# A change to a kernel

A Trainium2 kernel in Tile for eight cores. Each change is traced through the code before it is run; then its result is given, and at the end why.

## The inputs

From the reference program:

~~~python
D_MODEL = 1024
BATCH = 1
SEQ = 1024
DEPTH = 1
CONV_CH = D_MODEL // 2
CONV_WIDTH = 31
DA_HEADS = 4
DA_HEAD_DIM = 64
DA_V_DIM = 2 * DA_HEAD_DIM
ATTN_W = DA_HEADS * DA_V_DIM
N_BRANCH = 2
COL_CONV = 2 * CONV_CH
COL_Q = DA_HEADS * 2 * DA_HEAD_DIM
COL_K = DA_HEADS * 2 * DA_HEAD_DIM
COL_V = ATTN_W
COL_GATE = N_BRANCH * D_MODEL
IN_COLS = COL_CONV + COL_Q + COL_K + COL_V + COL_GATE
N_GROUPS = 4
EXPERTS_PER_GROUP = 8
N_EXPERTS = N_GROUPS * EXPERTS_PER_GROUP
TOP_K_IN_GROUP = 2
D_EXPERT = D_MODEL // 2
Q_BLOCK = 128
ROW_BLOCK = 128
EPS = 1e-6
kernel_name = "hybrid_conv_diffattn_hmoe_block"
_drawn_inputs = setup_float32
def setup_float32(seed: int = 0) -> dict:
    key = jax.random.key(0)
    ks = jax.random.split(key, 26)
    f32 = jnp.float32
    def nrm(k, shape, scale):
        return jax.random.normal(k, shape, f32) * scale
    L, D, C = DEPTH, D_MODEL, CONV_CH
    return {
        "x": nrm(ks[0], (BATCH, SEQ, D), 1.0),
        "attn_norm_g": 1.0 + nrm(ks[1], (L, D), 0.05),
        "w_in": nrm(ks[2], (L, D, IN_COLS), D ** -0.5),
        "conv_dw_w": nrm(ks[3], (L, CONV_WIDTH, C), CONV_WIDTH ** -0.5),
        "conv_dw_b": nrm(ks[4], (L, C), 0.02),
        "conv_ln_g": 1.0 + nrm(ks[5], (L, C), 0.05),
        "conv_ln_b": nrm(ks[6], (L, C), 0.02),
        "w_conv_out": nrm(ks[7], (L, C, D), C ** -0.5),
        "q_norm_g": 1.0 + nrm(ks[8], (L, DA_HEAD_DIM), 0.05),
        "k_norm_g": 1.0 + nrm(ks[9], (L, DA_HEAD_DIM), 0.05),
        "lambda_q1": nrm(ks[10], (L, DA_HEAD_DIM), 0.1),
        "lambda_k1": nrm(ks[11], (L, DA_HEAD_DIM), 0.1),
        "lambda_q2": nrm(ks[12], (L, DA_HEAD_DIM), 0.1),
        "lambda_k2": nrm(ks[13], (L, DA_HEAD_DIM), 0.1),
        "subln_g": 1.0 + nrm(ks[14], (L, DA_V_DIM), 0.05),
        "w_attn_out": nrm(ks[15], (L, ATTN_W, D), ATTN_W ** -0.5),
        "w_out": nrm(ks[16], (L, D, D), D ** -0.5),
        "ffn_norm_g": 1.0 + nrm(ks[17], (L, D), 0.05),
        "w_router_group": nrm(ks[18], (L, D, N_GROUPS), D ** -0.5),
        "b_router_group": nrm(ks[19], (L, N_GROUPS), 0.01),
        "w_router_expert": nrm(ks[20], (L, D, N_EXPERTS), D ** -0.5),
        "b_router_expert": nrm(ks[21], (L, N_EXPERTS), 0.01),
        "w_gate_e": nrm(ks[22], (L, N_EXPERTS, D, D_EXPERT), D ** -0.5),
        "w_up_e": nrm(ks[23], (L, N_EXPERTS, D, D_EXPERT), D ** -0.5),
        "w_down_e": nrm(ks[24], (L, N_EXPERTS, D_EXPERT, D), D_EXPERT ** -0.5),
    }
def setup_float32(seed=0):
    import zlib
    import numpy as np
    out = dict(_drawn_inputs(seed))
    spreads = {}
    factors = {'conv_ln_b': 3.378, 'lambda_q1': 4.68, 'b_router_group': 5.086, 'b_router_expert': 4.785}
    for name, (base, spread) in spreads.items():
        noise = np.random.default_rng([zlib.crc32(name.encode()), seed]).standard_normal(out[name].shape)
        drawn = base * np.exp(spread * noise) if base else spread * noise
        out[name] = __import__('jax').numpy.asarray(drawn.astype(out[name].dtype))
    for name, factor in factors.items():
        out[name] = (out[name] * factor).astype(out[name].dtype)
    return out
def setup_inputs():
    return {k: jnp.asarray(v).astype(jnp.bfloat16) for k, v in setup_float32(0).items()}
~~~

## The kernel

This version passes the check below.

~~~python
from contextlib import ExitStack
import concourse.bass as bass
from concourse import mybir
from concourse.masks import make_identity
BF = mybir.dt.bfloat16
F32 = mybir.dt.float32
I32 = mybir.dt.int32
U32 = mybir.dt.uint32
A = mybir.ActivationFunctionType
OP = mybir.AluOpType
AX = mybir.AxisListType
ET = mybir.EngineType
G8 = [list(range(8))]
EPS = 1e-6
NB = 8
def input_shard_spec():
    e = ("core_a", "core_b", "hbm")
    return {
        "w_gate_e": (None, e, None, None),
        "w_up_e": (None, e, None, None),
        "w_down_e": (None, e, None, None),
        "conv_dw_w": (None, None, e),
        "conv_dw_b": (None, e),
    }
def kernel(tc, ins, outs):
    nc = tc.nc
    pid = nc.sync.partition_id()
    V, S, PE, PL = nc.vector, nc.scalar, nc.tensor, nc.gpsimd
    with (
        tc.sbuf_pool(name="const", bufs=1) as cp,
        tc.sbuf_pool(name="big", bufs=1) as bp,
        tc.sbuf_pool(name="wts", bufs=1) as wp,
        tc.sbuf_pool(name="work", bufs=2) as wk,
        tc.psum_pool(name="ps", bufs=1) as pp,
        tc.tile_pool(name="dram", bufs=1, space=bass.MemoryType.DRAM) as dp,
        tc.manual_schedule(engines={ET.PE, ET.Activation, ET.DVE, ET.Pool, ET.SP}),
    ):
        def bank(shape, tag, bufs, dt=F32):
            return pp.tile(shape, dt, name="ps_" + tag, tag=tag, bufs=bufs)
        ident = cp.tile([128, 128], BF, name="ident")
        make_identity(nc, ident[:])
        ones = cp.tile([128, 128], BF, name="ones")
        V.memset(ones[:], 1.0)
        tri = cp.tile([128, 128], BF, name="tri")
        PL.affine_select(out=tri[:], in_=ones[:], pattern=[[1, 128]], compare_op=OP.is_ge,
                         fill=0.0, base=0, channel_multiplier=-1)
        stri = cp.tile([128, 128], BF, name="stri")
        PL.affine_select(out=stri[:], in_=ones[:], pattern=[[1, 128]], compare_op=OP.is_ge,
                         fill=0.0, base=-1, channel_multiplier=-1)
        negh = cp.tile([128, 16], F32, name="negh")
        V.memset(negh[:], -0.5)
        iota1 = cp.tile([128, 128], F32, name="iota1")
        PL.iota(iota1[:], [[1, 128]], base=1, channel_multiplier=0, allow_small_or_imprecise_dtypes=True)
        iota1b = cp.tile([128, 128], BF, name="iota1b")
        V.tensor_copy(iota1b[:], iota1[:])
        pcol = cp.tile([128, 1], F32, name="pcol")
        PL.iota(pcol[:], [[0, 1]], base=0, channel_multiplier=1, allow_small_or_imprecise_dtypes=True)
        w_in = ins["w_in"][0]
        xin = ins["x"][0]
        xs = [bp.tile([128, 1024], BF, name=f"x{b}", offset=b * 2048) for b in range(NB)]
        wall = bp.tile([128, 8, 384], BF, name="wall", offset=32768)
        wgt = bp.tile([128, 8, 256], BF, name="wgt", offset=38912)
        def wcol(off, n):
            return w_in[:, bass.ds(off, n)].rearrange("(k p) f -> p k f", p=128)
        def ldx(b):
            nc.sync.dma_start(out=xs[b][:], in_=xin[b * 128:(b + 1) * 128, :])
        rowa = cp.tile([8, 128], BF, name="rowa")
        S.dma_start(out=rowa[:], in_=ins["attn_norm_g"][0].rearrange("(k p) -> k p", p=128))
        rows = cp.tile([32, 128], BF, name="rows")
        V.memset(rows[:], 0.0)
        cw = cp.tile([32, 128], BF, name="cw")
        V.memset(cw[:], 0.0)
        ldx(0)
        ldx(1)
        nc.sync.dma_start(out=wall[:, :, 0:64], in_=wcol(1024 + pid * 64, 64))
        nc.sync.dma_start(out=wall[:, :, 64:128], in_=wcol(1536 + pid * 64, 64))
        nc.sync.dma_start(out=wall[:, :, 320:384], in_=wcol(512 + pid * 64, 64))
        nc.sync.dma_start(out=wall[:, :, 128:192], in_=wcol(pid * 64, 64))
        nc.sync.dma_start(out=wall[:, :, 192:320], in_=wcol(2048 + (pid // 2) * 128, 128))
        for b in range(2, 8):
            ldx(b)
        bc = cp.tile([128, 6, 64], BF, name="bc")
        dwb = cp.tile([128, 64], BF, name="dwb")
        br = cp.tile([128, 40], BF, name="br")
        V.memset(br[:, 4:8], -1e30)
        for i, n in enumerate(["q_norm_g", "k_norm_g"]):
            PL.dma_start(out=bc[:, i, :], in_=ins[n][0].partition_broadcast(128))
        PL.dma_start(out=cw[0:31, 0:64], in_=ins["conv_dw_w"][0])
        PL.dma_start(out=cw[1:31, 64:128], in_=ins["conv_dw_w"][0, 0:30, :])
        lng = wp.tile([128, 512], BF, name="lng")
        lnb = wp.tile([128, 512], BF, name="lnb")
        def late_loads():
            PL.dma_start(out=dwb[:], in_=ins["conv_dw_b"][0].partition_broadcast(128))
            PL.dma_start(out=rows[8:16, :], in_=ins["ffn_norm_g"][0].rearrange("(k p) -> k p", p=128))
            PL.dma_start(out=lng[:], in_=ins["conv_ln_g"][0].partition_broadcast(128))
            PL.dma_start(out=lnb[:], in_=ins["conv_ln_b"][0].partition_broadcast(128))
            PL.dma_start(out=rows[24:25, :], in_=ins["subln_g"][:, :])
            for i, n in enumerate(["lambda_q1", "lambda_k1", "lambda_q2", "lambda_k2"]):
                PL.dma_start(out=bc[:, 2 + i, :], in_=ins[n][0].partition_broadcast(128))
            PL.dma_start(out=br[:, 0:4], in_=ins["b_router_group"][0].partition_broadcast(128))
            PL.dma_start(out=br[:, 8:40], in_=ins["b_router_expert"][0].partition_broadcast(128))
        nc.sync.dma_start(out=wgt[:], in_=wcol(2560 + pid * 256, 256))
        xo = wp.tile([128, 1024], BF, name="xo")
        nc.sync.dma_start(out=xo[:], in_=xin[bass.ds(pid * 128, 128), :])
        wco = bp.tile([128, 4, 1024], BF, name="wco", offset=98304)
        nc.sync.dma_start(out=wco[:], in_=ins["w_conv_out"][0].rearrange("(k p) f -> p k f", p=128))
        wao = bp.tile([128, 4, 1024], BF, name="wao", offset=106496)
        nc.sync.dma_start(out=wao[:], in_=ins["w_attn_out"][0].rearrange("(k p) f -> p k f", p=128))
        wout = bp.tile([128, 8, 1024], BF, name="wout", offset=114688)
        nc.sync.dma_start(out=wout[:], in_=ins["w_out"][0].rearrange("(k p) f -> p k f", p=128))
        wr = wp.tile([128, 8, 40], BF, name="wr")
        PL.memset(wr[:, :, 4:8], 0.0)
        nc.sync.dma_start(out=wr[:, :, 0:4], in_=ins["w_router_group"][0].rearrange("(k p) f -> p k f", p=128))
        nc.sync.dma_start(out=wr[:, :, 8:40], in_=ins["w_router_expert"][0].rearrange("(k p) f -> p k f", p=128))
        GO = {0: (48, 56, 64), 1: (72, 80, 88), 2: (40, 32, 24), 3: (0, 8, 16)}
        weg, weu, wed = {}, {}, {}
        yd = [dp.tile([1152, 512], BF, name=f"yd{hf}") for hf in range(2)]
        def ld_e(w, e, gate=True):
            o = GO[e][w] * 1024
            if w < 2:
                t = (weg, weu)[w][e] = bp.tile([128, 8, 512], BF, name=f"w{w}e{e}", offset=o)
                src = ins[("w_gate_e", "w_up_e")[w]][0, e]
            else:
                t = wed[e] = bp.tile([128, 4, 1024], BF, name=f"w{w}e{e}", offset=o)
                src = ins["w_down_e"][0, e]
            if gate:
                V.memset(t[0:1, 0, 0:1], 0.0)
            nc.sync.dma_start(out=t[:], in_=src.rearrange("(k p) f -> p k f", p=128))
        def ld_z(hf):
            nc.sync.dma_start(out=yd[hf][0:1024, :].rearrange("(b p) f -> p b f", p=128),
                              in_=zero[:].unsqueeze(1).to_broadcast([128, 8, 512]))
        def rsq(out, ssq, n, scale):
            t = wk.tile([128, n], F32, name="rsq_t", tag=f"rsq{n}")
            PL.tensor_scalar(out=t[:], in0=ssq, scalar1=scale, scalar2=EPS, op0=OP.mult, op1=OP.add)
            PL.tensor_tensor(out=out, in0=t[:], in1=negh[:, 0:n], op=OP.pow)
        gat = cp.tile([128, 8], F32, name="gat")
        pt = bank([128, 8], "t", 2, BF)
        PE.transpose(pt[:], rowa[:], ident[0:8, 0:8])
        V.tensor_copy(gat[:], pt[:])
        def late_consts():
            pt = bank([128, 32], "t", 2, BF)
            PE.transpose(pt[:], rows[:], ident[0:32, 0:32])
            V.tensor_copy(gcol[:], pt[:])
            V.tensor_scalar_mul(subg[:], gcol[:, 24:25], 0.8)
        gcol = cp.tile([128, 32], F32, name="gcol")
        wrf = wp.tile([128, 8, 40], F32, name="wrf")
        identf = cp.tile([128, 128], F32, name="identf")
        vals = wp.tile([128, 8, 2, 4, 2], BF, name="vals")
        def wr_consts():
            late_consts()
            for k in range(8):
                V.tensor_scalar_mul(wrf[:, k, :], wr[:, k, :], gcol[:, 8 + k:9 + k])
            V.tensor_copy(identf[:], ident[:])
            V.tensor_copy(vals[:, :, 0, :, 0], pcol[:].unsqueeze(2).to_broadcast([128, 8, 4]))
            for b in range(8):
                V.memset(vals[:, b, 1, :, 0], 128.0 * (b + 1))
        def lam_consts():
            V.tensor_tensor(out=lp[:], in0=bc[:, 2:6:2, :], in1=bc[:, 3:6:2, :], op=OP.mult)
            V.tensor_reduce(out=ls[:], in_=lp[:], axis=AX.X, op=OP.add)
            S.activation(le[:], ls[:], A.Exp)
            V.tensor_tensor(out=nlam[:], in0=le[:, 1:2], in1=le[:, 0:1], op=OP.subtract)
            V.tensor_scalar_add(nlam[:], nlam[:], -0.2)
        subg = cp.tile([128, 1], F32, name="subg")
        cwt = cp.tile([128, 32], F32, name="cwt")
        wd = cp.tile([128, 16, 64], BF, name="wd")
        id2 = cp.tile([128, 64], BF, name="id2")
        def conv_consts():
            pt2 = bank([128, 32], "t", 2, BF)
            PE.transpose(pt2[:], cw[:], ident[0:32, 0:32])
            V.tensor_copy(cwt[:], pt2[:])
            V.tensor_copy(id2[0:64, :], ident[0:64, 0:64])
            V.tensor_copy(id2[64:128, :], ident[64:128, 64:128])
            for i in range(16):
                j = 30 - 2 * i
                V.tensor_scalar(out=wd[:, i, :], in0=id2[:], scalar1=cwt[:, j:j + 1], scalar2=0.5,
                                op0=OP.mult, op1=OP.mult)
        gqk = cp.tile([128, 64], F32, name="gqk")
        gqe = cp.tile([128, 64], F32, name="gqe")
        gmax = cp.tile([128, 1], F32, name="gmax")
        nbound = cp.tile([128, 1], F32, name="nbound")
        def qk_consts():
            V.scalar_tensor_tensor(out=gqk[:], in0=bc[:, 0, :], scalar=0.125, in1=bc[:, 1, :], op0=OP.mult, op1=OP.mult)
            V.tensor_scalar_mul(gqe[:], gqk[:], EPS ** -0.5)
            V.tensor_reduce(out=gmax[:], in_=gqk[:], axis=AX.X, op=OP.max, apply_absolute_value=True)
            V.tensor_scalar_mul(nbound[:], gmax[:], -64.0)
        lp = cp.tile([128, 2, 64], F32, name="lp")
        ls = cp.tile([128, 2], F32, name="ls")
        le = cp.tile([128, 2], F32, name="le")
        nlam = cp.tile([128, 1], F32, name="nlam")
        hT = bp.tile([128, 8, 1024], BF, name="hT", offset=16384)
        qkT = wp.tile([64, NB, 2, 128], BF, name="qkT", tag="tqk")
        va = wp.tile([128, NB, 193], BF, name="va", tag="tva")
        V.memset(va[:, :, 192:193], 1.0)
        y2 = wp.tile([128, 33 + 1024], BF, name="y2", tag="ty")
        V.memset(y2[:, 0:33], 0.0)
        osend = bp.tile([128, NB, 128], F32, name="osend", offset=0)
        csend = wp.tile([128, NB, 64], BF, name="csend")
        gsend = bp.tile([128, NB, 256], BF, name="gsend", offset=43008)
        ssx = cp.tile([128, 8], F32, name="ssx")
        msx = cp.tile([128, 8], F32, name="msx")
        rx = cp.tile([128, 8], F32, name="rx")
        ssq = cp.tile([128, 16], F32, name="ssq")
        rqk = cp.tile([128, 16], F32, name="rqk")
        cps = bank([128, NB, 64], "c", 1)
        pj = {}
        prs = {}
        ths = {}
        def st_t(b):
            p = bank([128, 8, 128], "t", 2, BF)
            for k in range(8):
                PE.transpose(p[:, k, :], xs[b][:, k * 128:(k + 1) * 128], ident[:])
            V.tensor_tensor(out=hT[:, :, b * 128:(b + 1) * 128], in0=p[:],
                            in1=gat[:].unsqueeze(2).to_broadcast([128, 8, 128]), op=OP.mult)
            junk = wk.tile([128, 1024], BF, name="junk", tag="ba")
            c = slice(b, b + 1)
            S.activation(junk[:], xs[b][:], A.Square, scale=0.03125, accum_out=ssx[:, c])
            PL.tensor_scalar(out=msx[:, c], in0=ssx[:, c], scalar1=EPS, scalar2=None, op0=OP.add)
            PL.tensor_tensor(out=rx[:, c], in0=msx[:, c], in1=negh[:, 0:1], op=OP.pow)
        def st_p(b):
            p = bank([128, 384], "m", 2)
            pj[b] = p
            for k in range(8):
                PE.matmul(p[:], hT[:, k, b * 128:(b + 1) * 128], wall[:, k, :], start=(k == 0), stop=(k == 7))
            sq = wk.tile([128, 128], BF, name="sq")
            for i in range(2):
                S.activation(sq[:, i * 64:(i + 1) * 64], p[:, i * 64:(i + 1) * 64], A.Square, scale=0.125 * EPS ** -0.5,
                             accum_out=ssq[:, 2 * b + i:2 * b + i + 1])
            c = slice(2 * b, 2 * b + 2)
            t = wk.tile([128, 2], F32, name="tqk")
            PL.tensor_scalar(out=t[:], in0=ssq[:, c], scalar1=msx[:, b:b + 1], scalar2=None, op0=OP.add)
            PL.tensor_tensor(out=rqk[:, c], in0=t[:], in1=negh[:, 0:2], op=OP.pow)
            th = wk.tile([128, 64], BF, name="th")
            S.activation(th[:], p[:, 320:384], A.Tanh, scale=rx[:, b:b + 1])
            S.mul(va[:, b, 0:192], p[:, 128:320], rx[:, b:b + 1])
            ths[b] = th
        def st_c(b):
            p = pj.pop(b)
            th = ths.pop(b)
            yy = wk.tile([128, 2, 64], BF, name="yy")
            V.scalar_tensor_tensor(out=yy[:], in0=th[:].unsqueeze(1).to_broadcast([128, 2, 64]), scalar=1.0,
                                   in1=va[:, b, 0:64].unsqueeze(1).to_broadcast([128, 2, 64]), op0=OP.add, op1=OP.mult)
            qk = wk.tile([128, 2, 64], BF, name="qk")
            V.scalar_tensor_tensor(out=qk[:, 0, :], in0=p[:, 0:64], scalar=rqk[:, 2 * b:2 * b + 1], in1=gqe[:],
                                   op0=OP.mult, op1=OP.mult)
            V.tensor_scalar(out=qk[:, 1, :], in0=p[:, 64:128], scalar1=rqk[:, 2 * b + 1:2 * b + 2],
                            scalar2=EPS ** -0.5, op0=OP.mult, op1=OP.mult)
            p2 = bank([128, 3, 128], "t", 2, BF)
            PE.transpose(p2[:, 2, :], yy[:].rearrange("p a c -> p (a c)"), ident[:])
            PE.transpose(p2[0:64, 0, :], qk[:, 0, :], ident[:])
            PE.transpose(p2[0:64, 1, :], qk[:, 1, :], ident[:])
            V.tensor_copy(qkT[:, b, :, :], p2[0:64, 0:2, :])
            V.tensor_copy(y2[0:64, 32 + b * 128:160 + b * 128], p2[0:64, 2, :])
            V.tensor_copy(y2[64:128, 33 + b * 128:161 + b * 128], p2[64:128, 2, :])
        def st_s(b):
            pr = wk.tile([128, NB, 128], BF, name="pr", tag="pr")
            prs[b] = pr
            for g in range(0, b + 1, 4):
                n = min(4, b + 1 - g)
                s = bank([128, 4, 128], "s", 2)
                for j in range(n):
                    PE.matmul(s[:, j, :], qkT[:, g + j, 1, :], qkT[:, b, 0, :], start=True, stop=True)
                S.activation(pr[:, g:g + n, :], s[:, 0:n, :], A.Exp, bias=nbound[:])
            V.tensor_tensor(out=pr[:, b, :], in0=pr[:, b, :], in1=tri[:], op=OP.mult)
        def st_o(b):
            pr = prs.pop(b)
            o = bank([128, 129], "o", 1)
            for kb in range(b + 1):
                PE.matmul(o[:], pr[:, kb, :], va[:, kb, 64:193], start=(kb == 0), stop=(kb == b))
            rl = wk.tile([128, 1], F32, name="rl")
            V.reciprocal(rl[:], o[:, 128:129])
            V.tensor_scalar_mul(osend[:, b, :], o[:, 0:128], rl[:])
        def st_v(b):
            for i in range(16):
                c0 = 32 + b * 128 - 2 * i
                PE.matmul(cps[:, b, :], y2[:, c0:c0 + 128], wd[:, i, :], start=(i == 0), stop=(i == 15),
                          skip_group_check=True)
        def st_g(b):
            p = bank([128, 256], "m", 2)
            for k in range(8):
                PE.matmul(p[:], hT[:, k, b * 128:(b + 1) * 128], wgt[:, k, :], start=(k == 0), stop=(k == 7))
            S.activation(gsend[:, b, :], p[:], A.Tanh, scale=rx[:, b:b + 1])
        crecv = wp.tile([128, 8, 64], BF, name="crecv")
        orecv = wp.tile([128, 8, 128], F32, name="orecv", tag="to")
        grecv = wp.tile([128, 8, 256], BF, name="grecv")
        wl = wp.tile([128, 8, 4], F32, name="wl")
        h2d = dp.tile([1024, 1024], BF, name="h2d")
        es = ExitStack()
        cc = es.enter_context(tc.collective(replica_groups=G8, sems=6, shared_outs=[crecv[:], orecv[:], grecv[:], wl[:], h2d[:]]))
        def exchange(i, out, in_, **pattern):
            inc = cc.remote_dma_broadcast_einops(out, in_, remote_sem=cc.sems[i], **pattern)
            cc.wait_inc(cc.sems[i], inc, acquire=[out])
        st_t(0)
        st_t(1)
        conv_consts()
        V.tensor_scalar_mul(wall[:, :, 320:384], wall[:, :, 320:384], 0.5)
        qk_consts()
        late_loads()
        for i in range(9):
            if i < 8:
                st_p(i)
            if i >= 1:
                st_c(i - 1)
            if i + 2 < 8:
                st_t(i + 2)
            if i >= 2:
                st_o(i - 2)
            if i >= 1:
                st_s(i - 1)
                st_v(i - 1)
            if i == 5:
                V.tensor_scalar_mul(wgt[:], wgt[:], 0.5)
                st_g(0)
            if 3 <= i <= 7:
                ld_e(*((0, 0), (1, 0), (2, 0), (0, 1), (1, 1))[i - 3])
            if i == 6:
                wr_consts()
        V.tensor_tensor(out=csend[:], in0=cps[:], in1=dwb[:].unsqueeze(1).to_broadcast([128, NB, 64]), op=OP.add)
        exchange(0, crecv[:], csend[:], rearrange="R p S c -> S p R c")
        st_o(7)
        exchange(1, orecv[:], osend[:], rearrange="R p S c -> S p R c")
        iota8 = cp.tile([128, 4, 8], F32, name="iota8")
        PL.iota(iota8[:], [[1, 4], [0, 8]], base=0, channel_multiplier=0, allow_small_or_imprecise_dtypes=True)
        iota32 = cp.tile([128, 32], F32, name="iota32")
        PL.iota(iota32[:], [[1, 32]], base=0, channel_multiplier=0, allow_small_or_imprecise_dtypes=True)
        dump = cp.tile([128, 4], F32, name="dump")
        PL.iota(dump[:], [[0, 4]], base=1152, channel_multiplier=1, allow_small_or_imprecise_dtypes=True)
        lam_consts()
        ld_e(2, 1)
        for b in range(1, 4):
            st_g(b)
        cr = crecv[:].rearrange("p r c -> p (r c)")
        st = wk.tile([128, 6], F32, name="st")
        V.bn_stats(st[:], cr)
        mv = wk.tile([128, 2], F32, name="mv")
        V.bn_aggr(mv[:], st[:])
        rc = wk.tile([128, 1], F32, name="rc")
        rsq(rc[:], mv[:, 1:2], 1, 1.0)
        cg = wk.tile([128, 512], F32, name="cg", tag="fb", bufs=1)
        V.scalar_tensor_tensor(out=cg[:], in0=cr, scalar=mv[:, 0:1], in1=lng[:], op0=OP.subtract, op1=OP.mult)
        od = wk.tile([128, 4, 128], F32, name="od", tag="fa")
        V.scalar_tensor_tensor(out=od[:], in0=orecv[:, 1:8:2, :], scalar=nlam[:], in1=orecv[:, 0:8:2, :],
                               op0=OP.mult, op1=OP.add)
        od2 = wk.tile([128, 4, 128], F32, name="od2", tag="fa")
        S.activation(od2[:], od[:], A.Square)
        cz = wk.tile([128, 512], BF, name="cz", tag="tg", bufs=2)
        V.scalar_tensor_tensor(out=cz[:], in0=cg[:], scalar=rc[:], in1=lnb[:], op0=OP.mult, op1=OP.add)
        ct = wk.tile([128, 512], BF, name="ct", tag="tg", bufs=2)
        S.activation(ct[:], cz[:], A.Tanh, scale=0.5)
        so = wk.tile([128, 4], F32, name="so")
        V.tensor_reduce(out=so[:], in_=od2[:], axis=AX.X, op=OP.add)
        ro = wk.tile([128, 4], F32, name="ro")
        rsq(ro[:], so[:], 4, 1.0 / 128)
        cn = wk.tile([128, 512], BF, name="cn", bufs=1)
        V.scalar_tensor_tensor(out=cn[:], in0=ct[:], scalar=1.0, in1=cz[:], op0=OP.add, op1=OP.mult)
        for b in range(4, 8):
            st_g(b)
        exchange(2, grecv[:], gsend[:], rearrange="R p S c -> S p R c")
        for e, w in ((2, 0), (2, 1), (2, 2)):
            ld_e(w, e, gate=False)
        xe = []
        for e in range(4):
            xe.append(wp.tile([128, 1024], BF, name=f"xe{e}"))
            PL.memset(xe[e][:], 0.0)
        pc = bank([128, 4, 128], "t", 2, BF)
        for k in range(4):
            PE.transpose(pc[:, k, :], cn[:, k * 128:(k + 1) * 128], ident[:])
        cT = wp.tile([128, 4, 128], BF, name="cT")
        S.copy(cT[:], pc[:])
        on = wk.tile([128, 4, 128], BF, name="on", bufs=1)
        for k in range(4):
            V.tensor_scalar_mul(on[:, k, :], od[:, k, :], ro[:, k:k + 1])
        pa = bank([128, 4, 128], "t", 2, BF)
        aT = wp.tile([128, 4, 128], BF, name="aT")
        gv = grecv[:].rearrange("p r c -> p (r c)")
        mg = wp.tile([128, 1024], BF, name="mg")
        mT = wp.tile([128, 8, 128], BF, name="mT", tag="tva")
        pc2 = [bank([128, 512], "s", 2) for hf in range(2)]
        pa2 = [bank([128, 512], "co"[1 - hf], 1) for hf in range(2)]
        def conv_mm(hf):
            for k in range(4):
                PE.matmul(pc2[hf][:], cT[:, k, :], wco[:, k, hf * 512:(hf + 1) * 512], start=(k == 0), stop=(k == 3))
        def attn_mm(hf):
            for k in range(4):
                PE.matmul(pa2[hf][:], aT[:, k, :], wao[:, k, hf * 512:(hf + 1) * 512], start=(k == 0), stop=(k == 3))
        conv_mm(0)
        for k in range(4):
            PE.transpose(pa[:, k, :], on[:, k, :], ident[:])
        V.tensor_scalar_mul(aT[:], pa[:], subg[:])
        conv_mm(1)
        attn_mm(0)
        attn_mm(1)
        px = [bank([128, 512], "m", 2) for hf in range(2)]
        def out_mm(hf, k0, k1):
            for k in range(k0, k1):
                PE.matmul(px[hf][:], mT[:, k, :], wout[:, k, hf * 512:(hf + 1) * 512], start=(k == 0), stop=(k == 7))
        for hf in range(2):
            sl = slice(hf * 512, (hf + 1) * 512)
            m0 = wk.tile([128, 512], F32, name="m0", tag="fa")
            V.scalar_tensor_tensor(out=m0[:], in0=gv[:, sl], scalar=1.0, in1=pc2[hf][:], op0=OP.add, op1=OP.mult)
            m1 = wk.tile([128, 512], F32, name="m1", tag="fb", bufs=1)
            V.scalar_tensor_tensor(out=m1[:], in0=gv[:, 1024 + hf * 512:1024 + (hf + 1) * 512], scalar=1.0,
                                   in1=pa2[hf][:], op0=OP.add, op1=OP.mult)
            V.scalar_tensor_tensor(out=mg[:, sl], in0=m0[:], scalar=0.5, in1=m1[:], op0=OP.mult, op1=OP.add)
            pm = bank([128, 4, 128], "t", 2, BF)
            for k in range(4):
                PE.transpose(pm[:, k, :], mg[:, hf * 512 + k * 128:hf * 512 + (k + 1) * 128], ident[:])
            S.copy(mT[:, hf * 4:hf * 4 + 4, :], pm[:])
            out_mm(0, hf * 4, hf * 4 + 4)
            if hf == 0:
                out_mm(1, 0, 4)
        x2 = wp.tile([128, 1024], F32, name="x2", tag="to")
        s2 = wk.tile([128, 2], F32, name="s2")
        junk2 = wk.tile([128, 1024], BF, name="junk2", tag="ba")
        h2T = wp.tile([128, 8, 128], F32, name="h2T", tag="tqk")
        s2t = wk.tile([128, 1], F32, name="s2t")
        r2 = wk.tile([128, 1], F32, name="r2")
        pl = bank([128, 40], "o", 1)
        ph = []
        def out_x2(hf):
            sl = slice(hf * 512, (hf + 1) * 512)
            V.scalar_tensor_tensor(out=x2[:, sl], in0=px[hf][:], scalar=0.5, in1=xo[:, sl], op0=OP.mult, op1=OP.add)
            S.activation(junk2[:, sl], x2[:, sl], A.Square, scale=0.03125, accum_out=s2[:, hf:hf + 1])
        def x2_t(q):
            ph.append(bank([128, 4, 128], "s", 2, F32))
            for k in range(4):
                PE.transpose(ph[q][:, k, :], x2[:, (q * 4 + k) * 128:(q * 4 + k + 1) * 128], identf[:])
        def logit_mm(q):
            for k in range(4 * q, 4 * q + 4):
                PE.matmul(pl[:], h2T[:, k, :], wrf[:, k, :], start=(k == 0), stop=(k == 7))
        out_x2(0)
        out_mm(1, 4, 8)
        x2_t(0)
        out_x2(1)
        V.tensor_copy(h2T[:, 0:4, :], ph[0][:])
        PL.tensor_scalar(out=s2t[:], in0=s2[:, 0:1], scalar1=s2[:, 1:2], scalar2=EPS, op0=OP.add, op1=OP.add)
        PL.tensor_tensor(out=r2[:], in0=s2t[:], in1=negh[:, 0:1], op=OP.pow)
        x2_t(1)
        S.copy(h2T[:, 4:6, :], ph[1][:, 0:2, :])
        V.tensor_copy(h2T[:, 6:8, :], ph[1][:, 2:4, :])
        logit_mm(0)
        logit_mm(1)
        h2 = wp.tile([128, 1024], BF, name="h2", tag="ty")
        for hf in range(2):
            V.tensor_scalar_mul(h2[:, hf * 512:(hf + 1) * 512], x2[:, hf * 512:(hf + 1) * 512], r2[:])
        def gather_h2(hf):
            exchange(3 + 2 * hf, h2d[:, hf * 512:(hf + 1) * 512], h2[:, hf * 512:(hf + 1) * 512],
                     repeat="R p f -> S (R p) f")
        gather_h2(0)
        lg = wp.tile([128, 40], F32, name="lg")
        V.scalar_tensor_tensor(out=lg[:], in0=pl[:], scalar=r2[:], in1=br[:], op0=OP.mult, op1=OP.add)
        gm = wk.tile([128, 8], F32, name="gm")
        V.max(gm[:], lg[:, 0:8])
        gi = wk.tile([128, 8], U32, name="gi")
        V.max_index(gi[:], gm[:], lg[:, 0:8])
        gif = wk.tile([128, 1], F32, name="gif")
        V.tensor_copy(gif[:], gi[:, 0:1])
        mk = wk.tile([128, 32], F32, name="mk")
        V.tensor_scalar(out=mk[:], in0=iota8[:].rearrange("p a b -> p (a b)"), scalar1=gif[:], scalar2=-1e30,
                        op0=OP.not_equal, op1=OP.mult)
        le2 = wk.tile([128, 32], F32, name="le2")
        V.tensor_tensor(out=le2[:], in0=mk[:], in1=lg[:, 8:40], op=OP.add)
        em = wk.tile([128, 8], F32, name="em")
        V.max(em[:], le2[:])
        nm = wk.tile([128, 1], F32, name="nm")
        PL.tensor_scalar(out=nm[:], in0=gm[:, 0:1], scalar1=-1.0, scalar2=None, op0=OP.mult)
        e2 = wk.tile([128, 1], F32, name="e2")
        S.activation(e2[:], em[:, 0:1], A.Exp, scale=-1.0, bias=em[:, 1:2])
        ge = wk.tile([128, 4], F32, name="ge")
        gs = wk.tile([128, 1], F32, name="gs")
        S.activation(ge[:], lg[:, 0:4], A.Exp, bias=nm[:], accum_out=gs[:])
        ei = wk.tile([128, 8], U32, name="ei")
        V.max_index(ei[:], em[:], le2[:])
        eif = wk.tile([128, 2], F32, name="eif")
        V.tensor_copy(eif[:], ei[:, 0:2])
        den = wk.tile([128, 1], F32, name="den")
        wb = wk.tile([128, 32], F32, name="wb")
        wa = wk.tile([128, 32], F32, name="wa")
        w1 = wk.tile([128, 1], F32, name="w1")
        V.tensor_scalar(out=wb[:], in0=iota32[:], scalar1=eif[:, 1:2], scalar2=e2[:], op0=OP.is_equal, op1=OP.mult)
        V.scalar_tensor_tensor(out=den[:], in0=e2[:], scalar=1.0, in1=gs[:], op0=OP.add, op1=OP.mult)
        V.scalar_tensor_tensor(out=wa[:], in0=iota32[:], scalar=eif[:, 0:1], in1=wb[:], op0=OP.is_equal, op1=OP.add)
        V.reciprocal(w1[:], den[:])
        wsd = wp.tile([128, 8, 4], F32, name="wsd")
        V.tensor_scalar_mul(wsd[:].rearrange("p a b -> p (a b)"), wa[:], w1[:])
        exchange(4, wl[:], wsd[:], rearrange="R p S c -> S p R c")
        gather_h2(1)
        es.close()
        rs = [bp.tile([128, 8, 512], BF, name=f"rs{hf}", offset=98304 + 8192 * hf) for hf in range(2)]
        fin = [bp.tile([128, 8, 512], BF, name=f"fin{hf}", offset=114688 + 8192 * hf) for hf in range(2)]
        fo = [wp.tile([128, 512], BF, name=f"fo{hf}") for hf in range(2)]
        es = ExitStack()
        cc = es.enter_context(tc.collective(replica_groups=G8, sems=4, shared_outs=[rs[0][:], rs[1][:], fin[0][:], fin[1][:]]))
        m = wk.tile([128, 8, 4], BF, name="m")
        V.tensor_scalar(out=m[:], in0=wl[:], scalar1=0.0, scalar2=None, op0=OP.is_gt)
        pq = bank([128, 36], "m", 2)
        PE.matmul(pq[:, 0:32], stri[:], m[:].rearrange("p a b -> p (a b)"), start=True, stop=False, skip_group_check=True)
        for j in range(1, 8):
            PE.matmul(pq[:, 4 * j:32], ones[:], m[:].rearrange("p a b -> p (a b)")[:, 0:32 - 4 * j], start=False,
                      stop=(j == 7), skip_group_check=True)
        V.tensor_copy(vals[:, :, 0, :, 1], wl[:])
        V.tensor_tensor(out=vals[:, :, 1, :, 1], in0=wl[:], in1=vals[:, :, 0, :, 1], op=OP.subtract)
        pos = wp.tile([128, 32], F32, name="pos")
        V.scalar_tensor_tensor(out=pos[:], in0=pq[:, 0:32], scalar=1.0, in1=m[:].rearrange("p a b -> p (a b)"),
                               op0=OP.add, op1=OP.mult)
        ids = wp.tile([128, 4], I32, name="ids")
        emp = wp.tile([128, 4], F32, name="emp")
        sid = wp.tile([128, 4], I32, name="sid")
        wsl = wp.tile([128, 4], F32, name="wsl")
        si = wp.tile([128, 4, 2], F32, name="si")
        ohs = {}
        def ex_oh(e):
            oh = ohs[e] = wk.tile([128, 8, 128], BF, name="oh", tag="ba")
            for b in range(8):
                V.tensor_scalar(out=oh[:, b, :], in0=iota1b[:], scalar1=pos[:, b * 4 + e:b * 4 + e + 1], scalar2=None,
                                op0=OP.is_equal)
        def ex_ids(e):
            oh = ohs.pop(e)
            pi = bank([128, 2], "co"[e % 2], 1)
            for b in range(8):
                for h in range(2):
                    PE.matmul(pi[:], oh[:, b, :], vals[:, b, h, e, :], start=(b == 0 and h == 0), stop=(b == 7 and h == 1))
            c = slice(e, e + 1)
            V.tensor_scalar_add(ids[:, c], pi[:, 0:1], -128.0)
            V.tensor_copy(si[:, e, :], pi[:])
            PL.indirect_dma_start(out=xe[e][:], out_offset=None, in_=h2d[:],
                                  in_offset=bass.IndirectOffsetOnAxis(ap=ids[:, c].bitcast(U32), axis=0),
                                  bounds_check=1023, oob_is_err=False)
        xts = {}
        hids = {}
        def ex_t(e):
            pe_ = bank([128, 8, 128], "t", 2, BF)
            for k in range(8):
                PE.transpose(pe_[:, k, :], xe[e][:, k * 128:(k + 1) * 128], ident[:])
            return pe_
        def ex_x(e, pe_=None):
            pe_ = pe_ or ex_t(e)
            xts[e] = wk.tile([128, 8, 128], BF, name="xT", tag="bb")
            V.tensor_tensor(out=xts[e][:], in0=pe_[:], in1=gcol[:, 8:16].unsqueeze(2).to_broadcast([128, 8, 128]),
                            op=OP.mult)
        pgs = {}
        def ex_g(e):
            pg = pgs[e] = bank([128, 4, 128], "m", 2)
            for f in range(4):
                for k in range(8):
                    PE.matmul(pg[:, f, :], weg[e][:, k, f * 128:(f + 1) * 128], xts[e][:, k, :], start=(k == 0), stop=(k == 7))
        def ex_u(e):
            xT, pg = xts.pop(e), pgs.pop(e)
            pu = bank([128, 4, 128], "s", 2)
            for f in range(4):
                for k in range(8):
                    PE.matmul(pu[:, f, :], weu[e][:, k, f * 128:(f + 1) * 128], xT[:, k, :], start=(k == 0), stop=(k == 7))
            tg = wk.tile([128, 4, 128], BF, name="tg")
            S.activation(tg[:], pg[:], A.Tanh, scale=0.5)
            sg = wk.tile([128, 4, 128], F32, name="sg", tag="fa")
            V.scalar_tensor_tensor(out=sg[:], in0=tg[:], scalar=1.0, in1=pg[:], op0=OP.add, op1=OP.mult)
            hids[e] = wp.tile([128, 4, 128], BF, name=f"hid{e}")
            V.tensor_tensor(out=hids[e][:], in0=sg[:], in1=pu[:], op=OP.mult)
        def ex_d(e, hf):
            py = bank([128, 512], "co"[hf], 1)
            for f in range(4):
                PE.matmul(py[:], hids[e][:, f, :], wed[e][:, f, hf * 512:(hf + 1) * 512], start=(f == 0), stop=(f == 3))
            ye = wk.tile([128, 512], BF, name="ye", tag="pr")
            S.mul(ye[:], py[:], wsl[:, e:e + 1])
            PL.indirect_dma_start(out=yd[hf][:],
                                  out_offset=bass.IndirectOffsetOnAxis(ap=sid[:, e:e + 1].bitcast(U32), axis=0),
                                  in_=ye[:], in_offset=None, bounds_check=1151, oob_is_err=True, compute_op=OP.add)
        def ex_slot_consts():
            V.scalar_tensor_tensor(out=emp[:], in0=si[:, :, 0], scalar=0.0, in1=dump[:], op0=OP.is_equal, op1=OP.mult)
            V.scalar_tensor_tensor(out=sid[:], in0=si[:, :, 0], scalar=-128.0, in1=emp[:], op0=OP.add, op1=OP.add)
            V.tensor_scalar_mul(wsl[:], si[:, :, 1], 0.5)
        for e in range(3):
            ex_oh(e)
            ex_ids(e)
        ex_oh(3)
        ex_x(0)
        ex_ids(3)
        zero = wp.tile([128, 512], BF, name="zero")
        V.memset(zero[:], 0.0)
        for hf in range(2):
            ld_z(hf)
        for w in range(3):
            ld_e(w, 3)
        ex_g(0)
        ex_slot_consts()
        ex_x(1)
        ex_u(0)
        for e in range(1, 4):
            ex_g(e)
            ex_d(e - 1, 0)
            ex_d(e - 1, 1)
            if e < 3:
                ex_x(e + 1)
            ex_u(e)
        ex_d(3, 0)
        ex_d(3, 1)
        def push(hf):
            exchange(hf, rs[hf][:], yd[hf][0:1024, :], rearrange="R (S p) f -> S p R f")
        def total(hf):
            pz = bank([128, 512], "m", 2)
            for r in range(8):
                PE.matmul(pz[:], ident[:], rs[hf][:, r, :], start=(r == 0), stop=(r == 7))
            V.tensor_tensor(out=fo[hf][:], in0=pz[:], in1=x2[:, hf * 512:(hf + 1) * 512], op=OP.add)
        push(0)
        push(1)
        total(0)
        exchange(2, fin[0][:], fo[0][:], repeat="R p f -> S p R f")
        total(1)
        exchange(3, fin[1][:], fo[1][:], repeat="R p f -> S p R f")
        es.close()
        for hf in range(2):
            nc.sync.dma_start(out=outs[0][0, :, hf * 512:(hf + 1) * 512].rearrange("(r p) f -> p r f", p=128),
                              in_=fin[hf][:])
~~~

## The check

Each version is built for the chip and then run in the instruction-level simulator with its race detector on. The run must end, and the outputs must be finite and agree with the reference within bounds. A version can fail by a data race, a semaphore race, a deadlock, NaN or inf, wrong values, a read of memory that it has not written, or a refusal by the build. The simulator fills memory that was never written with NaN and refuses most reads of bytes that still belong to an earlier tile. Tile gives a tile its slot at its first write; tiles of one tag take their slots in the order in which the code first writes them, while other ready work may be reordered; a deadlock over slots is found when the kernel is built.

## Change 1, to the kernel above

~~~diff
--- before.py
+++ after.py
@@ -1,7 +1,9 @@
 from contextlib import ExitStack
 import concourse.bass as bass
 from concourse import mybir
+from concourse.libnrt import CoreAddress, get_dma_mask_from_physical
 from concourse.masks import make_identity
+from concourse.replica_groups import logical_to_physical_core_id
 BF = mybir.dt.bfloat16
 F32 = mybir.dt.float32
 I32 = mybir.dt.int32
@@ -355,7 +357,7 @@
         for b in range(4, 8):
             st_g(b)
         exchange(2, grecv[:], gsend[:], rearrange="R p S c -> S p R c")
-        for e, w in ((2, 0), (2, 1), (2, 2)):
+        for e, w in ((2, 0), (2, 1), (2, 2), (3, 0)):
             ld_e(w, e, gate=False)
         xe = []
         for e in range(4):
@@ -487,7 +489,6 @@
         es.close()
         rs = [bp.tile([128, 8, 512], BF, name=f"rs{hf}", offset=98304 + 8192 * hf) for hf in range(2)]
         fin = [bp.tile([128, 8, 512], BF, name=f"fin{hf}", offset=114688 + 8192 * hf) for hf in range(2)]
-        fo = [wp.tile([128, 512], BF, name=f"fo{hf}") for hf in range(2)]
         es = ExitStack()
         cc = es.enter_context(tc.collective(replica_groups=G8, sems=4, shared_outs=[rs[0][:], rs[1][:], fin[0][:], fin[1][:]]))
         m = wk.tile([128, 8, 4], BF, name="m")
@@ -578,7 +579,7 @@
         V.memset(zero[:], 0.0)
         for hf in range(2):
             ld_z(hf)
-        for w in range(3):
+        for w in range(1, 3):
             ld_e(w, 3)
         ex_g(0)
         ex_slot_consts()
@@ -599,13 +600,25 @@
             pz = bank([128, 512], "m", 2)
             for r in range(8):
                 PE.matmul(pz[:], ident[:], rs[hf][:, r, :], start=(r == 0), stop=(r == 7))
-            V.tensor_tensor(out=fo[hf][:], in0=pz[:], in1=x2[:, hf * 512:(hf + 1) * 512], op=OP.add)
+            V.tensor_tensor(out=fin[hf][:, 0, :], in0=pz[:], in1=x2[:, hf * 512:(hf + 1) * 512], op=OP.add)
         push(0)
         push(1)
         total(0)
-        exchange(2, fin[0][:], fo[0][:], repeat="R p f -> S p R f")
         total(1)
-        exchange(3, fin[1][:], fo[1][:], repeat="R p f -> S p R f")
+        for arm in tc.SwitchCoreId([ET.Pool]):
+            rank = arm.logical % 8
+            def hop(src, dst):
+                at = [logical_to_physical_core_id(arm.logical - rank + r, arm.node_id_4) for r in (src, dst)]
+                to = CoreAddress.from_physical(at[1])
+                return to.pnc, to.rid, get_dma_mask_from_physical(*at)
+            for hf in range(2):
+                if rank:
+                    pnc, rid, mask = hop(rank, 0)
+                    cc.remote_dma(fin[hf][:, rank, :], fin[hf][:, 0, :], remote_sem=cc.sems[2 + hf], pid=pnc,
+                                  routing_id=rid, dma_engine_mask=mask)
+                else:
+                    total_inc = sum(bin(hop(r, 0)[2]).count("1") for r in range(1, 8))
+                    cc.wait_inc(cc.sems[2 + hf], total_inc, acquire=[fin[hf][:]])
         es.close()
         for hf in range(2):
             nc.sync.dma_start(out=outs[0][0, :, hf * 512:(hf + 1) * 512].rearrange("(r p) f -> p r f", p=128),
~~~

### Trace

1. The hunks, in order.
 - Imports: `CoreAddress`, `get_dma_mask_from_physical` and `logical_to_physical_core_id`.
 - Loads after exchange 2: the tuple list gains `(3, 0)`, so `ld_e(0, 3, gate=False)` runs there, on SBUF pool `big` at offset 0.
 - The two `fo` tiles (pool `wts`, 1 KiB per partition each) are removed.
 - The later loop becomes `range(1, 3)`, which drops the gated load of `weg[3]`.
 - `total` writes `fin[hf][:, 0, :]` instead of `fo[hf][:]`.
 - Exchanges 2 and 3 are replaced by `tc.SwitchCoreId([ET.Pool])` arms. These use `cc.remote_dma` on ranks 1 to 7 and `cc.wait_inc` on rank 0, with semaphores `cc.sems[2]` and `cc.sems[3]`.

2. The early load. `GO[3]` is `(0, 8, 16)`, so `weg[3]` covers bytes 0 to 8191 (8 x 512 x 2 = 8192). Earlier owners there are `x0` to `x3` (2048 bytes each) and `osend` (8 x 128 x 4 = 4096 bytes at offset 0). Could the load overwrite `osend` before it is sent? `osend` is read by `exchange(1, orecv[:], osend[:], ...)`, which stands earlier in the code. The tiles share addresses, so the first write of `weg[3]` depends on the release of `osend`, which follows all its accessors. The last reads of `x0` to `x3` are the transposes and Square activations of `st_t`, all in the main loop.

3. Does the missing gate matter? With `gate=False` the DMA is itself the first write, so it carries the release waits. On the sync queue it follows `(2, 2)`, which sits at 24576 to 32767 over `hT` and waits for `st_g(7)`. Nothing the `osend` send needs is issued later on that queue: exchange 1 and its data precede this point. No cycle appears.

4. Is `weg[3]` still loaded exactly once, under the same name? `(3, 0)` gives e=3, w=0 and sets `weg[3]`. The late loop does w=1 (8192 to 16383) and w=2 (16384 to 24575). `ex_g(3)` reads `weg[3]` and `ex_u(3)` reads `weu[3]`, both after their loads. This hunk closes.

5. `total(hf)`. `pz` is an F32 PSUM tile [128, 512], `x2` is F32 in SBUF, and the output slice is bf16 [128, 512] in SBUF. VectorE has one PSUM input and one SBUF input, which the Trainium skill's PSUM page allows. `fin[0]` starts at 114688 and `fin[1]` at 122880, both over `wout` (114688 to 131071). `wout` is last read by `out_mm(1, 4, 8)`, long before. `fin` is named in `shared_outs` when the collective opens, so remote writers start from an agreed address.

6. Rank 0 arm. `total_inc` sums the popcount of the mask for r = 1 to 7, and the senders use `hop(rank, 0)`, the same function with the same source and destination. For rank 3 in the group starting at 0, source 3 and destination 0 give the same mask on both sides. The wait therefore asks for the full sum, which no subset of the seven sends can meet. Each half has its own semaphore, `cc.sems[2]` or `cc.sems[3]`, separate from those of the two pushes. Whether `remote_dma` increments once per mask bit is not printed.

7. Do the senders' writes collide on rank 0? Rank 1 writes `fin[hf][:, 1, :]`, rank 4 slot 4, rank 7 slot 7, and rank 0 itself writes slot 0 with VectorE. The ranges are disjoint. The output DMA on rank 0 reads `fin[hf][:]` and is ordered by `acquire=[fin[hf][:]]` and by the dependency on VectorE. On rank 0 all eight slots are written, in row order r, so its output is complete.

8. Ranks 1 to 7. What writes `fin[hf][:, 1:8, :]` in their own SBUF? Take rank 3. Locally, `total(0)` writes `fin[0][:, 0, :]`, which is rank 3's block. It then sends that slice with `cc.remote_dma(fin[hf][:, rank, :], fin[hf][:, 0, :], ..., pid=pnc, ...)`, and the destination core comes from `hop(rank, 0)`, which is rank 0. No arm sends to rank 3: every `hop` call has destination 0. In the removed code, `repeat="R p f -> S p R f"` delivered all eight blocks to every core, and the wait for it ran on every core.

9. Does any line on rank 3 read the slots that nothing filled? The last lines stand outside the switch: `nc.sync.dma_start(out=outs[0][0, :, hf * 512:(hf + 1) * 512]..., in_=fin[hf][:])`. All cores run them, and `fin[hf][:]` covers slots 0 to 7. On rank 3, slots 1 to 7 of `fin[0]` are bytes 115712 to 122879 of each partition, last written by the `wout` load. They still hold `wout`'s data, and no write under the name `fin` reaches them on that core. Slot 0 holds rank 3's rows, which would also land at rows 0 to 127.

10. Could something make this harmless? `shared_outs` names the tiles, but no printed line fills them. The `acquire` in the rank 0 arm waits for remote data that arrives only on rank 0. If only rank 0's output were compared, the values there would be right, yet the read on the other seven cores still happens. The check refuses most reads of bytes that still belong to an earlier tile. Whether it counts `fin` as owner once the collective opens is not printed. If it does, the values on ranks 1 to 7 are still not the block's output.

11. Is the Pool-side order a hazard on the senders? `remote_dma` reads `fin[hf][:, 0, :]` after VectorE's write, which is a tracked dependency. The output DMA only reads the same slice, so read beside read is no race. The pushes read `yd` and are untouched.

12. Weighing. The moved weight load, the removed `fo` tiles and the semaphore count close, apart from the builder's unseen increment rule. The unclosed place is the unconditional final store on ranks 1 to 7, which reads seven slots of `fin` per half that nothing on those cores writes and that last held `wout`. It occurs on every schedule and comes before any comparison of values. The forecast is a refused read of another tile's bytes. The remaining chance of a pass rests on a check that tolerates those bytes and compares rank 0 alone.

Verdict before the run: it reads memory that it has not written, or goes out of bounds (chance of passing: 32 in 100).

### Result

The version read memory that it had not written, or went out of bounds.

~~~text
concourse.bass_interp.WorkerFailure: Worker process crashed during simulation: 2 (exit code 1), 3 (exit code 1), 4 (exit code 1), 5 (exit code 1), 6 (exit code 1), 7 (exit code 1), 8 (exit code 1)
Worker 2 raised RuntimeError: Attempt to read data for sbuf tensor fin0_1234 (id: 200) accessed memory that's potentially conflicting with
- wout_180 (line 111, id: 35)
(The other workers' errors are in this exception's `raised`, and on stderr.)
~~~

## Trying a fix

Step 9 found this fault. Workers 2 to 8 fit ranks 1 to 7, counting from 1; the read of `fin0_1234` (id 200) is the unconditional store, over bytes of `wout_180` (line 111, id 35). The store must run only where `cc.wait_inc` announces the gathered blocks, in the rank 0 arm.

~~~diff
--- before.py
+++ after.py
@@ -620,6 +620,5 @@
                     total_inc = sum(bin(hop(r, 0)[2]).count("1") for r in range(1, 8))
                     cc.wait_inc(cc.sems[2 + hf], total_inc, acquire=[fin[hf][:]])
+                    PL.dma_start(out=outs[0][0, :, hf * 512:(hf + 1) * 512].rearrange("(r p) f -> p r f", p=128),
+                                 in_=fin[hf][:])
         es.close()
-        for hf in range(2):
-            nc.sync.dma_start(out=outs[0][0, :, hf * 512:(hf + 1) * 512].rearrange("(r p) f -> p r f", p=128),
-                              in_=fin[hf][:])
~~~

Rank 0 alone stores, after its seven remote blocks and its own slot 0 are ready, so no core reads `wout` bytes as `fin`. The store moves to Pool because the switch covers only that engine. The main risk is that ranks 1 to 7 no longer write `outs[0]`: a check that compares every core's output would then find missing values. A smaller risk is the increment per mask bit. The gather design suggests that rank 0's output is the one that counts, which leaves a moderate chance. Chance of passing: 62 in 100.

The patched version passed the check.

The run confirms that the read is gone, that rank 0's store in its own arm works, and that the check needs no output from ranks 1 to 7; the patched version was not run on a chip. The patch cures the fault and keeps the gather to rank 0. It gives up the writes of `outs[0]` on the other cores. The cause's "must run only where" is too strong: filling all slots on every core would also do.

## Why change 1 failed

The deciding rule, that most reads of bytes that still belong to an earlier tile are refused, is the check's own, and the message shows it. The removed `repeat="R p f -> S p R f"` exchanges protected the store by filling all slots on every core. By the code, a chip would store stale `wout` bytes on ranks 1 to 7 while rank 0's slots are all written; not run.

The trace in hindsight. The forecast was right. Step 9 decided it, and its bytes 115712 to 122879 recount.

Step 2 is false in "all in the main loop": `st_t(0)` and `st_t(1)` stand before `for i in range(9)`. Step 8's "the wait for it ran on every core" is loose: `cc.wait_inc` by default executes nothing, and the wait on each core was that of the later accesses to the buffer in `acquire=`, here the store. Step 11's "only reads the same slice" is loose: `in_=fin[hf][:]` reads eight slots, though beside the send's read of slot 0 it is still no race.

Step 5's "agreed address" from `shared_outs` is a guess. Step 6 rests on an increment rule not printed; the patched version keeps that count and ends, so the announced total was reached. Step 10's doubt is settled: naming `fin` in `shared_outs` did not make it owner of those bytes.

To carry over. When an exchange that filled a buffer on every core becomes sends to one core, check each remaining read of that buffer that still runs on the other cores and name who writes every slice it covers.
